# A change to a kernel

A Trainium2 kernel in Tile. Each change is traced through the code before it is run; then its result is given, and at the end why.

## The reference

~~~python
import jax, jax.numpy as jnp
from jax import lax
import numpy as np
D_MODEL = 2048
BATCH = 1
SEQ = 256
DEPTH = 2
N_MIXERS = 2
N_A_LAYERS = (DEPTH + 1) // 2
N_B_LAYERS = DEPTH // 2
BRANCH_WIDTH = D_MODEL
SGU_CHUNK = 128
SGU_GROUPS = 16
SGU_GROUP_WIDTH = BRANCH_WIDTH // SGU_GROUPS
MOBA_HEADS = 16
MOBA_HEAD_DIM = BRANCH_WIDTH // MOBA_HEADS
MOBA_BLOCK = 256
MOBA_TOP_K = 3
MOBA_Q_CHUNK = 16
PLE_DIM = 256
LN_EPS = 1e-5
DEEPNORM_ALPHA = (2 * DEPTH) ** 0.25
DEEPNORM_BETA = (8 * DEPTH) ** -0.25
kernel_name = "hybrid_sgu_moba_deepnorm_ple"
def layer_norm(x, g, b):
    xf = x.astype(jnp.float32)
    mu = jnp.mean(xf, axis=-1, keepdims=True)
    var = jnp.mean(jnp.square(xf - mu), axis=-1, keepdims=True)
    y = (xf - mu) * lax.rsqrt(var + LN_EPS)
    return (y * g.astype(jnp.float32) + b.astype(jnp.float32)).astype(x.dtype)
def sgu_mixer(x, w_in, v_g, v_b, w_s, b_s):
    B, S, _ = x.shape
    W = BRANCH_WIDTH
    h = x @ w_in
    uv = jax.nn.gelu(h[..., :2 * W])
    z = h[..., 2 * W:]
    u, v = uv[..., :W], uv[..., W:]
    v = layer_norm(v, v_g, v_b)
    nc = S // SGU_CHUNK
    v = v.reshape(B, nc, SGU_CHUNK, SGU_GROUPS, SGU_GROUP_WIDTH)
    causal = jnp.tril(jnp.ones((SGU_CHUNK, SGU_CHUNK), dtype=bool))
    w_causal = jnp.where(causal[None], w_s, jnp.zeros_like(w_s))
    s = jnp.einsum('gts,bnsgc->bntgc', w_causal, v) + b_s.T[None, None, :, :, None]
    s = s.reshape(B, S, W)
    return u * s * jax.nn.silu(z)
def moba_mixer(x, w_in):
    B, S, _ = x.shape
    H, hd, BLK, QC = MOBA_HEADS, MOBA_HEAD_DIM, MOBA_BLOCK, MOBA_Q_CHUNK
    h = x @ w_in
    q, k, v, z = jnp.split(h, 4, axis=-1)
    def heads(t):
        return t.reshape(B, S, H, hd).transpose(0, 2, 1, 3)
    q = heads(q) * (hd ** -0.5)
    k, v = heads(k), heads(v)
    nb = -(-S // BLK)
    pad = ((0, 0), (0, 0), (0, nb * BLK - S), (0, 0))
    k_blocks = jnp.pad(k, pad).reshape(B, H, nb, BLK, hd)
    v_blocks = jnp.pad(v, pad).reshape(B, H, nb, BLK, hd)
    k_mean = jnp.mean(k_blocks, axis=3)
    n_sel = min(MOBA_TOP_K, nb)
    blk_ids = jnp.arange(nb)
    b_ix = jnp.arange(B)[:, None, None, None]
    h_ix = jnp.arange(H)[None, :, None, None]
    neg_inf = jnp.float32(-jnp.inf)
    def chunk(c):
        q0 = c * QC
        qc = lax.dynamic_slice_in_dim(q, q0, QC, axis=2)
        own = q0 // BLK
        gate = jnp.einsum('bhqd,bhnd->bhqn', qc, k_mean).astype(jnp.float32)
        gate = jnp.where((blk_ids < own)[None, None, None, :], gate, neg_inf)
        _, idx = lax.top_k(gate, n_sel)
        slot_valid = jnp.repeat(jnp.arange(n_sel) < own, BLK)
        k_sel = k_blocks[b_ix, h_ix, idx].reshape(B, H, QC, n_sel * BLK, hd)
        v_sel = v_blocks[b_ix, h_ix, idx].reshape(B, H, QC, n_sel * BLK, hd)
        s_sel = jnp.einsum('bhqd,bhqkd->bhqk', qc, k_sel).astype(jnp.float32)
        s_sel = jnp.where(slot_valid[None, None, None, :], s_sel, neg_inf)
        k_own = lax.dynamic_slice_in_dim(k_blocks, own, 1, axis=2)[:, :, 0]
        v_own = lax.dynamic_slice_in_dim(v_blocks, own, 1, axis=2)[:, :, 0]
        s_own = jnp.einsum('bhqd,bhkd->bhqk', qc, k_own).astype(jnp.float32)
        q_pos = q0 + jnp.arange(QC)
        k_pos = own * BLK + jnp.arange(BLK)
        s_own = jnp.where((k_pos[None, :] <= q_pos[:, None])[None, None], s_own, neg_inf)
        probs = jax.nn.softmax(jnp.concatenate([s_sel, s_own], axis=-1), axis=-1).astype(v.dtype)
        o = jnp.einsum('bhqk,bhqkd->bhqd', probs[..., :n_sel * BLK], v_sel)
        o = o + jnp.einsum('bhqk,bhkd->bhqd', probs[..., n_sel * BLK:], v_own)
        return o
    out = lax.map(chunk, jnp.arange(S // QC))
    out = out.transpose(1, 0, 3, 2, 4).reshape(B, S, H * hd)
    return out * jax.nn.silu(z)
def setup_inputs(seed: int = 0) -> dict:
    key = jax.random.key(seed)
    ks = jax.random.split(key, 14)
    D, W = D_MODEL, BRANCH_WIDTH
    f32 = jnp.float32
    x = jax.random.normal(ks[0], (BATCH, SEQ, D), f32)
    p = jax.random.normal(ks[1], (DEPTH, BATCH, SEQ, PLE_DIM), f32)
    w_in_a = jax.random.normal(ks[2], (N_A_LAYERS, D, 3 * W), f32) * D ** -0.5
    sgu_norm_g = 1.0 + 0.05 * jax.random.normal(ks[3], (N_A_LAYERS, W), f32)
    sgu_norm_b = 0.05 * jax.random.normal(ks[4], (N_A_LAYERS, W), f32)
    w_s = jax.random.normal(ks[5], (N_A_LAYERS, SGU_GROUPS, SGU_CHUNK, SGU_CHUNK), f32) * SGU_CHUNK ** -0.5
    b_s = 1.0 + 0.1 * jax.random.normal(ks[6], (N_A_LAYERS, SGU_GROUPS, SGU_CHUNK), f32)
    w_in_b = jax.random.normal(ks[7], (N_B_LAYERS, D, 4 * W), f32) * D ** -0.5
    w_out = jax.random.normal(ks[8], (DEPTH, W, D), f32) * (W ** -0.5 * DEEPNORM_BETA)
    ln_g = 1.0 + 0.05 * jax.random.normal(ks[9], (DEPTH, D), f32)
    ln_b = 0.05 * jax.random.normal(ks[10], (DEPTH, D), f32)
    w_ple_gate = jax.random.normal(ks[11], (DEPTH, D, D), f32) * D ** -0.5
    w_ple_proj = jax.random.normal(ks[12], (DEPTH, PLE_DIM, D), f32) * PLE_DIM ** -0.5
    return {"x": x, "p": p, "w_in_a": w_in_a, "sgu_norm_g": sgu_norm_g,
            "sgu_norm_b": sgu_norm_b, "w_s": w_s, "b_s": b_s, "w_in_b": w_in_b,
            "w_out": w_out, "ln_g": ln_g, "ln_b": ln_b,
            "w_ple_gate": w_ple_gate, "w_ple_proj": w_ple_proj}
def reference(x, p, w_in_a, sgu_norm_g, sgu_norm_b, w_s, b_s, w_in_b,
              w_out, ln_g, ln_b, w_ple_gate, w_ple_proj):
    for i in range(DEPTH):
        j = i // N_MIXERS
        if i % N_MIXERS == 0:
            y = sgu_mixer(x, w_in_a[j], sgu_norm_g[j], sgu_norm_b[j], w_s[j], b_s[j])
        else:
            y = moba_mixer(x, w_in_b[j])
        y = y @ w_out[i]
        x = layer_norm(DEEPNORM_ALPHA * x + y, ln_g[i], ln_b[i])
        x = x + jax.nn.sigmoid(x @ w_ple_gate[i]) * (p[i] @ w_ple_proj[i])
    return x
_drawn_inputs = setup_inputs
def setup_inputs(seed=0):
    import zlib
    import numpy as np
    out = dict(_drawn_inputs(seed))
    spreads = {}
    factors = {'sgu_norm_g': 23.188, 'sgu_norm_b': 22.864, 'b_s': 5.06}
    for name, (base, spread) in spreads.items():
        noise = np.random.default_rng([zlib.crc32(name.encode()), seed]).standard_normal(out[name].shape)
        drawn = base * np.exp(spread * noise) if base else spread * noise
        out[name] = __import__('jax').numpy.asarray(drawn.astype(out[name].dtype))
    for name, factor in factors.items():
        out[name] = (out[name] * factor).astype(out[name].dtype)
    return out
~~~

## The kernel

This version passes the check below.

~~~python
from contextlib import ExitStack
import concourse.bass as bass
import concourse.tile as tile
from concourse import mybir
from concourse._compat import with_exitstack
from concourse.masks import make_identity
F32 = mybir.dt.float32
F32R = mybir.dt.float32r
AF = mybir.ActivationFunctionType
ALU = mybir.AluOpType
P = 128
D = 2048
S = 256
KT = D // P
NM = S // P
NS = D // 512
PLE = 256
DEPTH = 2
EPS = 1e-5
ALPHA = (2 * DEPTH) ** 0.25
HD = 128
QK_SCALE = HD ** -0.5
MASKED = -3.0e38
AHEAD = 2
WARM = 8
PP_AHEAD = (1, 2)
PP_BEFORE = 3
PP_MID = 5
PARTS = 2
NT4 = 21
NT2 = 18
def f32(ap):
    return ap.bitcast(F32)
@with_exitstack
def decoder_trunk(ctx: ExitStack, tc: tile.TileContext, xT, pT, wv_a, wu_a, wz_a, w_sT, b_s,
                  wv_b, wqkz_b, w_out, w_gate, w_proj, cols, out):
    nc = tc.nc
    consts = ctx.enter_context(tc.tile_pool(name="consts", bufs=1))
    wpool = ctx.enter_context(tc.tile_pool(name="wpool", bufs=3))
    act = ctx.enter_context(tc.tile_pool(name="act", bufs=1))
    small = ctx.enter_context(tc.tile_pool(name="small", bufs=4))
    psum = ctx.enter_context(tc.tile_pool(name="psum", bufs=8, space=bass.MemoryType.PSUM))
    def t2(name):
        return act.tile([P, 512], F32, name=name, tag="t2", bufs=NT2)
    def t4(name):
        return act.tile([P, 1024], F32R, name=name, tag="t4", bufs=NT4)
    def bank(name):
        return psum.tile([P, 512], F32, name=name, tag="bank", bufs=8)
    def in2(t):
        return t.rearrange("p (i s) -> p i s", i=2)
    def split(src, n="s", g=2):
        t = t4(n).rearrange("p (g h s) -> p g h s", g=g, h=2)
        src = src.rearrange("p (g s) -> p g s", g=g)
        nc.scalar.activation(t[:, :, 0, :], src, AF.Copy)
        nc.vector.tensor_sub(t[:, :, 1, :], src, f32(t[:, :, 0, :]))
        return t
    def of_two(t):
        return [t[:, i] for i in range(2)]
    chunks = [wv_a[k] for k in range(KT)] + [wu_a[f] for f in range(KT)] + [wz_a[f] for f in range(KT)]
    for i in range(DEPTH):
        if i == 1:
            chunks += [wv_b[h, c] for h in range(2) for c in range(KT // 2)]
            chunks += [wqkz_b[j * KT + h] for h in range(KT) for j in range(2)]
            chunks += [wqkz_b[2 * KT + f] for f in range(KT)]
        chunks += [w_out[i, f] for f in range(KT)]
        chunks += [w_proj[i, h] for h in range(2)]
        chunks += [w_gate[i, f] for f in range(KT)]
    ready = []
    taken = [0]
    def load_weights():
        src = chunks[len(ready)]
        hi = wpool.tile([P, D], F32R, name="wh", tag="wh")
        lo = wpool.tile([P, D], F32R, name="wl", tag="wl")
        parts = 4 if len(ready) < 3 else PARTS
        n = D // parts
        for i in range(parts):
            c = slice(i * n, (i + 1) * n)
            raw = wpool.tile([P, D // PARTS], F32, name="wr", tag="wr", bufs=4)[:, 0:n]
            nc.sync.dma_start(raw, src[:, c])
            nc.scalar.activation(hi[:, c], raw, AF.Copy)
            nc.vector.tensor_sub(lo[:, c], raw, f32(hi[:, c]))
        ready.append((hi, lo))
    def weights(ahead=AHEAD):
        while len(ready) < min(taken[0] + 1 + ahead, len(chunks)):
            load_weights()
        taken[0] += 1
        hl, ready[taken[0] - 1] = ready[taken[0] - 1], None
        return hl
    ident = consts.tile([P, P], F32, name="ident")
    make_identity(nc, ident)
    ones = consts.tile([P, P], F32R, name="ones")
    nc.gpsimd.memset(f32(ones), 1.0)
    avg = consts.tile([P, P], F32R, name="avg")
    nc.gpsimd.memset(f32(avg), 1.0 / D)
    half = consts.tile([P, NM], F32, name="half")
    nc.gpsimd.memset(half, -0.5)
    col = consts.tile([P, 6, KT], F32, name="col")
    nc.gpsimd.dma_start(col, cols)
    causal = consts.tile([P, 3, P], F32, name="causal")
    nc.gpsimd.memset(causal, 0.0)
    for b in (0, 2):
        nc.gpsimd.affine_select(out=causal[:, b, :], in_=causal[:, b, :], pattern=[[-1, P]],
                                compare_op=ALU.is_ge, fill=MASKED, base=0, channel_multiplier=1)
    later = []
    def at(units, f, *args):
        later.append([units, f, args])
    def tick():
        due = [t for t in later if t[0] <= 1]
        later[:] = [[n - 1, f, a] for n, f, a in later if n > 1]
        for _, f, a in due:
            f(*a)
    def column_units(n, xs, step=KT):
        ps = [bank("f") for _ in range(n)]
        ws_ = []
        for k0 in range(0, KT, step):
            for u in range(n):
                if k0 == 0:
                    ws_.append([t.rearrange("p (k c) -> p k c", k=KT) for t in weights()])
                wh, wl = ws_[u]
                for k in range(k0, k0 + step):
                    hh = (ps[u], wh[:, k, :], xs[k].rearrange("p h s -> p (h s)"))
                    lh = (ps[u][:, 0:S], wl[:, k, :], xs[k][:, 0, :])
                    for j, m in enumerate((hh, lh) if k < KT - 1 else (lh, hh)):
                        nc.tensor.matmul(*m, start=k == 0 and j == 0, stop=k == KT - 1 and j == 1,
                                         skip_group_check=True)
                if k0 + step == KT:
                    tick()
        return ps
    def halves_sum(o, ps):
        nc.scalar.activation(o, ps[:, 0:S], AF.Copy)
        nc.vector.tensor_add(o, o, ps[:, S:2 * S])
    def row_unit(banks, ks, xs, order=None):
        NN = len(banks[0])
        wh, wl = (t.rearrange("p (k n c) -> p k n c", k=len(ks), n=NN) for t in weights())
        def three(i, m, ns):
            k = ks[i]
            c = slice(m * P, (m + 1) * P)
            xh, xl = xs[k][:, 0, c], xs[k][:, 1, c]
            for n in ns:
                nc.tensor.matmul(banks[m][n], xh, wh[:, i, n, :], start=k == 0, stop=False)
                nc.tensor.matmul(banks[m][n], xh, wl[:, i, n, :], start=False, stop=False)
            for n in ns:
                nc.tensor.matmul(banks[m][n], xl, wh[:, i, n, :], start=False, stop=k == KT - 1)
        if order:
            for m, n in order:
                for i in range(len(ks)):
                    three(i, m, [n])
        else:
            for i in range(len(ks)):
                for m in range(NM):
                    three(i, m, range(NN))
        tick()
    warm = bank("warm")
    for _ in range(WARM):
        nc.tensor.matmul(warm[:, 0:P], ident, ident, start=True, stop=True)
    xs = [None] * KT
    def load_x(k):
        raw = t2("xr")
        nc.sync.dma_start(in2(raw), xT[:, k:k + 2, :])
        xs[k:k + 2] = of_two(split(raw, "x"))
    ws, bs, q4 = [None] * 4, [None] * 4, [None] * 4
    def load_mixing(j):
        raw = t2("wsr")
        c = slice(j * 512, (j + 1) * 512)
        nc.sync.dma_start(raw, w_sT[:, c])
        nc.gpsimd.affine_select(out=raw, in_=raw, pattern=[[0, 4], [1, P]], compare_op=ALU.is_ge,
                                fill=0.0, base=0, channel_multiplier=-1)
        ws[j] = split(raw, "ws", 4)
        bs[j] = t2("bs")
        nc.sync.dma_start(bs[j], b_s[c].partition_broadcast(P))
    def mixing_bias(j):
        rp = bank("rs")
        rp4 = rp.rearrange("p (g t) -> p g t", g=4)
        nc.tensor.matmul(rp4, ones, ws[j][:, :, 0, :], start=True, stop=False)
        nc.tensor.matmul(rp4, ones, ws[j][:, :, 1, :], start=False, stop=True)
        q4[j] = t2("q4")
        for i in range(4):
            c = slice(i * P, (i + 1) * P)
            nc.vector.scalar_tensor_tensor(q4[j][:, c], rp[:, c], col[:, 1, 4 * j + i:4 * j + i + 1],
                                           bs[j][:, c], op0=ALU.mult, op1=ALU.add)
    load_x(0)
    for j in range(4):
        at(5 + 2 * j, load_mixing, j)
    vb = [[bank("v") for _ in range(NS)] for _ in range(NM)]
    for k in range(KT):
        row_unit(vb, (k,), xs, [(m, n) for m in range(NM) for n in range(NS)] if k == KT - 1 else None)
        if k % 2 == 0 and k + 2 < KT:
            load_x(k + 2)
    v = [[None] * NS for _ in range(NM)]
    vst = small.tile([P, NM, NS, 6], F32, name="vst")
    vmv = small.tile([P, NM, 2], F32, name="vmv")
    vs = [[None] * NS for _ in range(NM)]
    for m in range(NM):
        for n in range(NS):
            v[m][n] = t2("v")
            nc.scalar.activation(v[m][n], vb[m][n], AF.Gelu_apprx_tanh)
            nc.vector.bn_stats(vst[:, m, n, :], v[m][n])
        nc.vector.bn_aggr(vmv[:, m, :], vst[:, m])
    vrs = small.tile([P, NM], F32, name="vrs")
    nc.vector.tensor_scalar(vrs, vmv[:, :, 1], EPS, None, op0=ALU.add)
    nc.gpsimd.tensor_tensor(vrs, vrs, half, op=ALU.pow)
    def norm_v(n):
        for m in range(NM):
            nc.vector.tensor_scalar(v[m][n], v[m][n], vmv[:, m, 0:1], vrs[:, m:m + 1],
                                    op0=ALU.subtract, op1=ALU.mult)
            vs[m][n] = split(v[m][n], "vn", 1)[:, 0]
    us = [None] * (KT // 2)
    def spatial(f):
        s = t2("s")
        for i in range(2):
            g = 2 * f + i
            sp = bank("sp").rearrange("p (m h t) -> p m h t", m=NM, h=2)
            w = ws[g // 4][:, g % 4]
            for m in range(NM):
                vh, vl = (vs[m][g // 4][:, j, (g % 4) * P:(g % 4 + 1) * P] for j in range(2))
                nc.tensor.matmul(sp[:, m], vh, w, start=True, stop=False, skip_group_check=True)
                nc.tensor.matmul(sp[:, m, 0, :], vl, w[:, 0, :], start=False, stop=True,
                                 skip_group_check=True)
            q = q4[g // 4][:, (g % 4) * P:(g % 4 + 1) * P]
            o = s[:, i * S:(i + 1) * S].rearrange("p (m t) -> p m t", m=NM)
            nc.vector.scalar_tensor_tensor(o, sp[:, :, 0, :], col[:, 0, g:g + 1],
                                           q[:, None, :].to_broadcast([P, NM, P]), op0=ALU.mult, op1=ALU.add)
            nc.vector.scalar_tensor_tensor(o, sp[:, :, 1, :], col[:, 0, g:g + 1], o,
                                           op0=ALU.mult, op1=ALU.add)
        nc.vector.tensor_mul(us[f], us[f], s)
    def feature_pairs(emit, xs, first=1):
        for j in range(KT // 2):
            t = t2("fp")
            ps = []
            if j == 0 and first > 1:
                ps = column_units(2, xs, first)
            for i in range(2):
                b = ps[i] if ps else column_units(1, xs)[0]
                halves_sum(t[:, i * S:(i + 1) * S], b)
            emit(j, t)
    for n in range(NS):
        at(2 * n + 1, norm_v, n)
        at(2 * n + 2, mixing_bias, n)
    for f in range(KT // 2):
        at(2 * f + 5, spatial, f)
    def gelu_u(j, t):
        nc.scalar.activation(t, t, AF.Gelu_apprx_tanh)
        us[j] = t
    feature_pairs(gelu_u, xs)
    def gated(o):
        br = []
        def emit(j, t):
            nc.scalar.activation(t, t, AF.Silu)
            nc.vector.tensor_mul(t, t, o[j])
            br.extend(of_two(split(t, "b")))
        feature_pairs(emit, xs)
        return br
    br = gated(us)
    def after(i, br, R):
        ps_ = t2("pr")
        nc.sync.dma_start(in2(ps_), pT[i])
        pk = of_two(split(ps_, "p"))
        acc = t2("acc")
        sd, sq = acc[:, 0:S], acc[:, S:2 * S]
        def rows(f):
            return R[f // 2][:, (f % 2) * S:(f % 2 + 1) * S]
        def residual(f, ps):
            r = rows(f)
            nc.vector.scalar_tensor_tensor(r, r, ALPHA, ps[:, 0:S], op0=ALU.mult, op1=ALU.add)
            nc.vector.tensor_add(r, r, ps[:, S:2 * S])
        def center(f, q):
            nc.vector.tensor_sub(rows(f), rows(f), shift)
            nc.scalar.activation(q, rows(f), AF.Square)
        def gather(f):
            q = t2("q")[:, 0:S]
            center(f, sq if f == 0 else q)
            if f == 0:
                nc.vector.tensor_copy(sd, rows(0))
            else:
                nc.vector.tensor_add(sd, sd, rows(f))
                nc.vector.tensor_add(sq, sq, q)
        acc0 = t2("acc0")
        c0 = acc0[:, 0:S]
        shift = acc0[:, S:2 * S]
        H = KT // 2
        for f in range(H):
            if f % 2 == 0:
                pair_ = column_units(2, br, 8) if f == 0 else None
            ps = pair_[f] if f < 2 else column_units(1, br)[0]
            residual(f, ps)
            if f == 1:
                nc.vector.tensor_add(c0, rows(0), rows(1))
            elif f:
                nc.vector.tensor_add(c0, c0, rows(f))
        ch = t4("ch")
        nc.scalar.activation(ch[:, 0:S], c0, AF.Copy)
        nc.vector.tensor_sub(ch[:, S:2 * S], c0, f32(ch[:, 0:S]))
        for f in range(H, KT):
            ps = column_units(1, br)[0]
            if f == H:
                cb = bank("cb")
                nc.tensor.matmul(cb[:, 0:S], avg, ch[:, 0:S], start=True, stop=False)
                nc.tensor.matmul(cb[:, 0:S], avg, ch[:, S:2 * S], start=False, stop=True)
                nc.scalar.activation(shift, cb[:, 0:S], AF.Copy, scale=2.0)
            residual(f, ps)
            if f < KT - 1:
                gather(f - H)
                if f == KT - 2:
                    gather(H - 1)
                gather(f)
        q = t2("q")[:, 0:S]
        center(KT - 1, q)
        ah = split(acc, "ah", 1)[:, 0]
        dh = t4("dh").rearrange("p (h d s) -> p h d s", h=2, d=2)
        for d, src in enumerate((rows(KT - 1), q)):
            nc.scalar.activation(dh[:, 0, d, :], src, AF.Copy)
            nc.vector.tensor_sub(dh[:, 1, d, :], src, f32(dh[:, 0, d, :]))
        pp = []
        wp = []
        def embed(j):
            if j % 4 == 0:
                wp[:] = [t.rearrange("p (k c) -> p k c", k=2) for t in weights(PP_AHEAD[j // 4])]
            wh, wl = wp
            ps = bank("pp")
            for u in range(2):
                o = ps[:, u * S:(u + 1) * S]
                c = slice(((2 * j + u) % 8) * P, ((2 * j + u) % 8 + 1) * P)
                for k in range(2):
                    nc.tensor.matmul(o, wh[:, k, c], pk[k][:, 0, :], start=k == 0, stop=False)
                    nc.tensor.matmul(o, wh[:, k, c], pk[k][:, 1, :], start=False, stop=False)
                    nc.tensor.matmul(o, wl[:, k, c], pk[k][:, 0, :], start=False, stop=k == 1)
            pp.append(t2("pp"))
            nc.scalar.activation(pp[j], ps, AF.Copy)
        st = bank("st")
        for j in range(PP_BEFORE):
            embed(j)
        nc.tensor.matmul(st, avg, ah[:, 0, :], start=True, stop=False)
        nc.tensor.matmul(st, avg, ah[:, 1, :], start=False, stop=False)
        for h in range(2):
            nc.tensor.matmul(st, avg, dh[:, h].rearrange("p d s -> p (d s)"), start=False, stop=h == 1)
        mr = t2("mr")
        mu, var = mr[:, 0:S], mr[:, S:2 * S]
        nc.scalar.activation(mu, st[:, 0:S], AF.Copy)
        nc.scalar.activation(var, mu, AF.Square)
        nc.vector.scalar_tensor_tensor(var, st[:, S:2 * S], EPS, var, op0=ALU.add, op1=ALU.subtract)
        rv = small.tile([P, NM], F32, name="rv")
        diag = t2("diag")[:, 0:S]
        for m in range(NM):
            c = slice(m * P, (m + 1) * P)
            nc.vector.scalar_tensor_tensor(diag[:, c], var[:, c], 1.0, ident, op0=ALU.mult, op1=ALU.mult,
                                           accum_out=rv[:, m:m + 1])
        nc.gpsimd.tensor_tensor(rv, rv, half, op=ALU.pow)
        for m in range(NM):
            nc.vector.tensor_scalar(diag[:, m * P:(m + 1) * P], ident, rv[:, m:m + 1], None, op0=ALU.mult)
        for j in range(PP_BEFORE, PP_MID):
            embed(j)
        rb = bank("rb")
        nc.tensor.matmul(rb[:, 0:S], f32(ones), diag, start=True, stop=True)
        rstd = rb[:, 0:S]
        gcol, bcol = 2 + 2 * i, 3 + 2 * i
        xn = []
        def norm_pair(j):
            r2 = in2(R[j])
            nc.vector.tensor_sub(r2, r2, mu[:, None, :].to_broadcast([P, 2, S]))
            nc.vector.tensor_mul(r2, r2, rstd[:, None, :].to_broadcast([P, 2, S]))
            for u in range(2):
                k = 2 * j + u
                nc.scalar.activation(r2[:, u, :], r2[:, u, :], AF.Identity, scale=col[:, gcol, k:k + 1],
                                     bias=col[:, bcol, k:k + 1])
            xn.extend(of_two(split(R[j], "xn")))
        for j in range(KT // 2):
            norm_pair(j)
            if PP_MID + j < KT // 2:
                embed(PP_MID + j)
        xo = []
        def emit(j, t):
            for c in ([slice(0, 512)] if i < DEPTH - 1 else [slice(0, S), slice(S, 2 * S)]):
                nc.scalar.activation(t[:, c], t[:, c], AF.Sigmoid)
                nc.vector.tensor_mul(t[:, c], t[:, c], pp[j][:, c])
                nc.vector.tensor_add(R[j][:, c], R[j][:, c], t[:, c])
            if i < DEPTH - 1:
                xo.extend(of_two(split(R[j], "x2")))
            else:
                for u in range(2):
                    nc.sync.dma_start(out[(2 * j + u) * P:(2 * j + u + 1) * P, :], R[j][:, u * S:(u + 1) * S])
        feature_pairs(emit, xn, 4)
        return xo
    x0 = [t2("x0") for _ in range(KT // 2)]
    for j in range(KT // 2):
        nc.sync.dma_start(in2(x0[j]), xT[:, 2 * j:2 * j + 2, :])
    xs = after(0, br, x0)
    vk = [[None] * NS for _ in range(NM)]
    order = [(m, n) for m in range(NM) for n in range(2)]
    for h in range(2):
        banks = [[bank("y") for _ in range(2)] for _ in range(NM)]
        for c in range(KT // 2):
            row_unit(banks, (2 * c, 2 * c + 1), xs, order if c == KT // 2 - 1 else None)
        for m, n in order:
            vk[m][2 * h + n] = split(banks[m][n], "vk", 1)[:, 0]
    oT = [None] * (KT // 2)
    blocks = (slice(0, P), slice(P, 3 * P))
    w3 = slice(0, 3 * P)
    def scores(h, qk):
        qh, ql = qk[:, 0, 0, :], qk[:, 0, 1, :]
        kh, kl = qk[:, 1, 0, :], qk[:, 1, 1, :]
        c0, c1 = slice(0, P), slice(P, S)
        sc = bank("sc")
        o = sc.rearrange("p (a b) -> p a b", b=P)[:, 0:4:3, :]
        nc.tensor.matmul(o, qh[:, c0], qk[:, 1, :, c0], start=True, stop=False, skip_group_check=True)
        nc.tensor.matmul(sc[:, c0], ql[:, c0], kh[:, c0], start=False, stop=True, skip_group_check=True)
        o = sc[:, blocks[1]]
        nc.tensor.matmul(o, qh[:, c1], kh, start=True, stop=False, skip_group_check=True)
        nc.tensor.matmul(o, qh[:, c1], kl, start=False, stop=False, skip_group_check=True)
        nc.tensor.matmul(o, ql[:, c1], kh, start=False, stop=True, skip_group_check=True)
        s = t2("sm")
        nc.vector.tensor_add(s[:, w3], sc[:, w3], causal.rearrange("p a b -> p (a b)"))
        nc.vector.tensor_add(s[:, c0], s[:, c0], sc[:, 3 * P:4 * P])
        mx = small.tile([P, NM], F32, name="mx")
        sm = small.tile([P, NM], F32, name="sum")
        for m in range(NM):
            nc.vector.tensor_reduce(mx[:, m:m + 1], s[:, blocks[m]], axis=mybir.AxisListType.X, op=ALU.max)
        nc.vector.tensor_scalar(mx, mx, -QK_SCALE, None, op0=ALU.mult)
        for m in range(NM):
            nc.scalar.activation(s[:, blocks[m]], s[:, blocks[m]], AF.Exp, scale=QK_SCALE,
                                 bias=mx[:, m:m + 1], accum_out=sm[:, m:m + 1])
        nc.vector.reciprocal(sm, sm)
        for m in range(NM):
            nc.vector.tensor_scalar(s[:, blocks[m]], s[:, blocks[m]], sm[:, m:m + 1], None, op0=ALU.mult)
        at(2, probs, h, s)
    def probs(h, s):
        tp = bank("pt")
        for b in range(3):
            nc.tensor.transpose(tp[:, b * P:(b + 1) * P], s[:, b * P:(b + 1) * P], ident)
        p = t4("pb").rearrange("p (h s) -> p h s", h=2)
        nc.scalar.activation(p[:, 0, w3], tp[:, w3], AF.Copy)
        nc.vector.tensor_sub(p[:, 1, w3], tp[:, w3], f32(p[:, 0, w3]))
        at(1, values, h, p)
    def values(h, p):
        ov = bank("ov")
        hc = slice((h % 4) * HD, (h % 4 + 1) * HD)
        c0, c1 = slice(0, S), slice(2 * P, 3 * P)
        vh, vl = (vk[0][h // 4][:, j, hc] for j in range(2))
        nc.tensor.matmul(ov[:, 0:S], vh, p[:, 0, c0], start=True, stop=False, skip_group_check=True)
        nc.tensor.matmul(ov[:, 0:S], vh, p[:, 1, c0], start=False, stop=False, skip_group_check=True)
        nc.tensor.matmul(ov[:, 0:S], vl, p[:, 0, c0], start=False, stop=True, skip_group_check=True)
        vh, vl = (vk[1][h // 4][:, j, hc] for j in range(2))
        nc.tensor.matmul(ov[:, S:2 * S].rearrange("p (h s) -> p h s", h=2), vh, p[:, :, c1],
                         start=True, stop=False, skip_group_check=True)
        nc.tensor.matmul(ov[:, S:S + P], vl, p[:, 0, c1], start=False, stop=True, skip_group_check=True)
        if h % 2 == 0:
            oT[h // 2] = t2("o")
        o = oT[h // 2][:, (h % 2) * S:(h % 2 + 1) * S]
        nc.scalar.activation(o, ov[:, 0:S], AF.Copy)
        for a in (2, 3):
            nc.vector.tensor_add(o[:, P:S], o[:, P:S], ov[:, a * P:(a + 1) * P])
    def head(h, t):
        at(1, scores, h, split(t, "qk"))
    for h in range(KT):
        t = t2("qk")
        for j in range(2):
            halves_sum(t[:, j * S:(j + 1) * S], column_units(1, xs)[0])
        head(h, t)
    br = gated(oT)
    after(1, br, x0)
def kernel(x, p, w_in_a, sgu_norm_g, sgu_norm_b, w_s, b_s, w_in_b, w_out, ln_g, ln_b,
           w_ple_gate, w_ple_proj):
    import numpy as np
    import concourse.bacc as bacc
    from concourse.bass_utils import run_bass_kernel_spmd
    def lay(a):
        return np.ascontiguousarray(np.asarray(a))
    def by_column(w):
        w = np.asarray(w)
        return lay(w.reshape(w.shape[0] // P, P, w.shape[1] // P, P).transpose(2, 1, 0, 3)).reshape(
            w.shape[1] // P, P, -1)
    def by_half(w):
        w = np.asarray(w)
        return lay(w.reshape(w.shape[0] // (2 * P), 2, P, 2, D // 2).transpose(3, 0, 2, 1, 4)).reshape(
            2, w.shape[0] // (2 * P), P, D)
    x, p, w_in_a, w_in_b = (np.asarray(a) for a in (x, p, w_in_a, w_in_b))
    wa, wb = w_in_a[0], w_in_b[0]
    def tiles_of(a):
        a = np.asarray(a)
        return a.reshape(-1, KT, P).transpose(2, 0, 1)
    ln_g, ln_b = np.asarray(ln_g), np.asarray(ln_b)
    vecs = np.stack([np.asarray(sgu_norm_g)[0], np.asarray(sgu_norm_b)[0], ln_g[0], ln_b[0], ln_g[1], ln_b[1]])
    arrays = {
        "xT": lay(x[0].T.reshape(KT, P, S).transpose(1, 0, 2)),
        "pT": lay(p[:, 0].transpose(0, 2, 1).reshape(DEPTH, PLE // P, P, S).transpose(0, 2, 1, 3)),
        "wv_a": lay(wa[:, D:2 * D].reshape(KT, P, D)),
        "wu_a": by_column(wa[:, :D]),
        "wz_a": by_column(wa[:, 2 * D:]),
        "w_sT": lay(np.asarray(w_s)[0].transpose(2, 0, 1).reshape(P, KT * P)),
        "b_s": lay(np.asarray(b_s)[0].reshape(-1)),
        "wv_b": by_half(wb[:, 2 * D:3 * D]),
        "wqkz_b": by_column(np.concatenate([wb[:, :2 * D], wb[:, 3 * D:]], axis=1)),
        "w_out": np.stack([by_column(w) for w in np.asarray(w_out)]),
        "w_gate": np.stack([by_column(w) for w in np.asarray(w_ple_gate)]),
        "w_proj": np.stack([by_half(w)[:, 0] for w in np.asarray(w_ple_proj)]),
        "cols": lay(tiles_of(vecs)),
    }
    nc = bacc.Bacc("TRN2", target_bir_lowering=False, num_devices=1)
    args = [nc.dram_tensor(f"in_{k}", a.shape, mybir.dt.from_np(a.dtype), kind="ExternalInput").ap()
            for k, a in arrays.items()]
    o = nc.dram_tensor("out", (D, S), F32, kind="ExternalOutput").ap()
    with tile.TileContext(nc) as tc:
        decoder_trunk(tc, *args, o)
    r = run_bass_kernel_spmd(nc, [{f"in_{k}": a for k, a in arrays.items()}], core_ids=[0])
    return lay(r.results[0]["out"].T).reshape(1, S, D)
~~~

## The check

Each version is built for the chip and then run in the instruction-level simulator with its race detector on. The run must end, and the outputs must be finite and agree with the reference within bounds. A version can fail by a data race, a semaphore race, a deadlock, NaN or inf, wrong values, a read of memory that it has not written, or a refusal by the build. The simulator fills memory that was never written with NaN and refuses most reads of bytes that still belong to an earlier tile. Tile gives a tile its slot at its first write; tiles of one tag take their slots in the order in which the code first writes them, while other ready work may be reordered; a deadlock over slots is found when the kernel is built.

## Change 1, to the kernel above

~~~diff
--- before.py
+++ after.py
@@ -24,8 +24,8 @@
 AHEAD = 2
 WARM = 8
 PP_AHEAD = (1, 2)
-PP_BEFORE = 3
-PP_MID = 5
+PP_MID = 2
+ON_POOL = (2, 4, 6)
 PARTS = 2
 NT4 = 21
 NT2 = 18
@@ -109,7 +109,7 @@
         later[:] = [[n - 1, f, a] for n, f, a in later if n > 1]
         for _, f, a in due:
             f(*a)
-    def column_units(n, xs, step=KT):
+    def column_units(n, xs, step=KT, joined=False):
         ps = [bank("f") for _ in range(n)]
         ws_ = []
         for k0 in range(0, KT, step):
@@ -118,11 +118,15 @@
                     ws_.append([t.rearrange("p (k c) -> p k c", k=KT) for t in weights()])
                 wh, wl = ws_[u]
                 for k in range(k0, k0 + step):
-                    hh = (ps[u], wh[:, k, :], xs[k].rearrange("p h s -> p (h s)"))
                     lh = (ps[u][:, 0:S], wl[:, k, :], xs[k][:, 0, :])
-                    for j, m in enumerate((hh, lh) if k < KT - 1 else (lh, hh)):
-                        nc.tensor.matmul(*m, start=k == 0 and j == 0, stop=k == KT - 1 and j == 1,
-                                         skip_group_check=True)
+                    if joined:
+                        ms = [(ps[u][:, 0:S], wh[:, k, :], xs[k][:, h, :]) for h in range(2)] + [lh]
+                    else:
+                        ms = [(ps[u], wh[:, k, :], xs[k].rearrange("p h s -> p (h s)"))]
+                        ms.insert(k < KT - 1, lh)
+                    for j, m in enumerate(ms):
+                        nc.tensor.matmul(*m, start=k == 0 and j == 0,
+                                         stop=k == KT - 1 and j == len(ms) - 1, skip_group_check=True)
                 if k0 + step == KT:
                     tick()
         return ps
@@ -223,8 +227,8 @@
             nc.vector.scalar_tensor_tensor(o, sp[:, :, 1, :], col[:, 0, g:g + 1], o,
                                            op0=ALU.mult, op1=ALU.add)
         nc.vector.tensor_mul(us[f], us[f], s)
-    def feature_pairs(emit, xs, first=1):
-        for j in range(KT // 2):
+    def feature_pairs(emit, xs, first=1, n=KT // 2):
+        for j in range(n):
             t = t2("fp")
             ps = []
             if j == 0 and first > 1:
@@ -259,30 +263,27 @@
         sd, sq = acc[:, 0:S], acc[:, S:2 * S]
         def rows(f):
             return R[f // 2][:, (f % 2) * S:(f % 2 + 1) * S]
-        def residual(f, ps):
-            r = rows(f)
-            nc.vector.scalar_tensor_tensor(r, r, ALPHA, ps[:, 0:S], op0=ALU.mult, op1=ALU.add)
-            nc.vector.tensor_add(r, r, ps[:, S:2 * S])
-        def center(f, q):
-            nc.vector.tensor_sub(rows(f), rows(f), shift)
-            nc.scalar.activation(q, rows(f), AF.Square)
-        def gather(f):
-            q = t2("q")[:, 0:S]
-            center(f, sq if f == 0 else q)
-            if f == 0:
-                nc.vector.tensor_copy(sd, rows(0))
-            else:
-                nc.vector.tensor_add(sd, sd, rows(f))
-                nc.vector.tensor_add(sq, sq, q)
         acc0 = t2("acc0")
         c0 = acc0[:, 0:S]
         shift = acc0[:, S:2 * S]
         H = KT // 2
+        def square(f, q):
+            nc.scalar.activation(q, rows(f), AF.Square)
+        def gather(f):
+            if f == 0:
+                square(f, sq)
+                nc.vector.tensor_copy(sd, rows(0))
+            else:
+                q = t2("q")[:, 0:S]
+                square(f, q)
+                nc.vector.tensor_add(sd, sd, rows(f))
+                nc.vector.tensor_add(sq, sq, q)
+        first = column_units(2, br, 8)
         for f in range(H):
-            if f % 2 == 0:
-                pair_ = column_units(2, br, 8) if f == 0 else None
-            ps = pair_[f] if f < 2 else column_units(1, br)[0]
-            residual(f, ps)
+            ps = first[f] if f < 2 else column_units(1, br)[0]
+            r = rows(f)
+            nc.vector.scalar_tensor_tensor(r, r, ALPHA, ps[:, 0:S], op0=ALU.mult, op1=ALU.add)
+            nc.vector.tensor_add(r, r, ps[:, S:2 * S])
             if f == 1:
                 nc.vector.tensor_add(c0, rows(0), rows(1))
             elif f:
@@ -291,25 +292,44 @@
         nc.scalar.activation(ch[:, 0:S], c0, AF.Copy)
         nc.vector.tensor_sub(ch[:, S:2 * S], c0, f32(ch[:, 0:S]))
         for f in range(H, KT):
-            ps = column_units(1, br)[0]
+            last = f == KT - 1
+            ps = column_units(1, br, joined=last)[0]
             if f == H:
                 cb = bank("cb")
                 nc.tensor.matmul(cb[:, 0:S], avg, ch[:, 0:S], start=True, stop=False)
                 nc.tensor.matmul(cb[:, 0:S], avg, ch[:, S:2 * S], start=False, stop=True)
                 nc.scalar.activation(shift, cb[:, 0:S], AF.Copy, scale=2.0)
-            residual(f, ps)
-            if f < KT - 1:
-                gather(f - H)
-                if f == KT - 2:
-                    gather(H - 1)
-                gather(f)
+            r = rows(f)
+            if f == H:
+                nc.vector.scalar_tensor_tensor(r, r, ALPHA, shift, op0=ALU.mult, op1=ALU.subtract)
+            nc.vector.tensor_add(r, r, ps[:, 0:S])
+            if not last:
+                nc.vector.tensor_add(r, r, ps[:, S:2 * S])
+                n = rows(f + 1)
+                nc.vector.scalar_tensor_tensor(n, n, ALPHA, shift, op0=ALU.mult, op1=ALU.subtract)
+                for o in ([f - H, f] if f < KT - 2 else [f - H, H - 1, f]):
+                    if o < H:
+                        nc.vector.tensor_sub(rows(o), rows(o), shift)
+                    gather(o)
         q = t2("q")[:, 0:S]
-        center(KT - 1, q)
-        ah = split(acc, "ah", 1)[:, 0]
-        dh = t4("dh").rearrange("p (h d s) -> p h d s", h=2, d=2)
-        for d, src in enumerate((rows(KT - 1), q)):
-            nc.scalar.activation(dh[:, 0, d, :], src, AF.Copy)
-            nc.vector.tensor_sub(dh[:, 1, d, :], src, f32(dh[:, 0, d, :]))
+        square(KT - 1, q)
+        st, rb = bank("st"), bank("rb")
+        for j, (d_, q_) in enumerate(((sd, sq), (rows(KT - 1), q))):
+            for u, src in enumerate((d_, q_)):
+                for m in range(NM):
+                    nc.tensor.matmul(st[:, 2 * m + u:2 * m + u + 1], src[:, m * P:(m + 1) * P], f32(avg[:, 0:1]),
+                                     start=j == 0, stop=j == 1, skip_group_check=True)
+            nc.tensor.matmul(rb[:, 0:S], f32(avg), d_, start=j == 0, stop=j == 1)
+        mu = t2("mu")[:, 0:S]
+        nc.scalar.activation(mu, rb[:, 0:S], AF.Copy)
+        st2 = st[:, 0:2 * NM].rearrange("p (m u) -> p m u", u=2)
+        rv = small.tile([P, NM], F32, name="rv")
+        nc.scalar.activation(rv, st2[:, :, 0], AF.Square)
+        nc.vector.scalar_tensor_tensor(rv, st2[:, :, 1], EPS, rv, op0=ALU.add, op1=ALU.subtract)
+        nc.gpsimd.tensor_tensor(rv, rv, half, op=ALU.pow)
+        diag = t2("diag")[:, 0:S]
+        for m in range(NM):
+            nc.vector.tensor_scalar(diag[:, m * P:(m + 1) * P], ident, rv[:, m:m + 1], None, op0=ALU.mult)
         pp = []
         wp = []
         def embed(j):
@@ -326,60 +346,51 @@
                     nc.tensor.matmul(o, wl[:, k, c], pk[k][:, 0, :], start=False, stop=k == 1)
             pp.append(t2("pp"))
             nc.scalar.activation(pp[j], ps, AF.Copy)
-        st = bank("st")
-        for j in range(PP_BEFORE):
+        for j in range(PP_MID):
             embed(j)
-        nc.tensor.matmul(st, avg, ah[:, 0, :], start=True, stop=False)
-        nc.tensor.matmul(st, avg, ah[:, 1, :], start=False, stop=False)
-        for h in range(2):
-            nc.tensor.matmul(st, avg, dh[:, h].rearrange("p d s -> p (d s)"), start=False, stop=h == 1)
-        mr = t2("mr")
-        mu, var = mr[:, 0:S], mr[:, S:2 * S]
-        nc.scalar.activation(mu, st[:, 0:S], AF.Copy)
-        nc.scalar.activation(var, mu, AF.Square)
-        nc.vector.scalar_tensor_tensor(var, st[:, S:2 * S], EPS, var, op0=ALU.add, op1=ALU.subtract)
-        rv = small.tile([P, NM], F32, name="rv")
-        diag = t2("diag")[:, 0:S]
-        for m in range(NM):
-            c = slice(m * P, (m + 1) * P)
-            nc.vector.scalar_tensor_tensor(diag[:, c], var[:, c], 1.0, ident, op0=ALU.mult, op1=ALU.mult,
-                                           accum_out=rv[:, m:m + 1])
-        nc.gpsimd.tensor_tensor(rv, rv, half, op=ALU.pow)
-        for m in range(NM):
-            nc.vector.tensor_scalar(diag[:, m * P:(m + 1) * P], ident, rv[:, m:m + 1], None, op0=ALU.mult)
-        for j in range(PP_BEFORE, PP_MID):
-            embed(j)
-        rb = bank("rb")
-        nc.tensor.matmul(rb[:, 0:S], f32(ones), diag, start=True, stop=True)
-        rstd = rb[:, 0:S]
-        gcol, bcol = 2 + 2 * i, 3 + 2 * i
+        nc.tensor.matmul(rb[:, S:2 * S], f32(ones), diag, start=True, stop=True, skip_group_check=True)
+        rstd = rb[:, S:2 * S]
+        gcol, bcol = col[:, 2 + 2 * i], col[:, 3 + 2 * i]
         xn = []
         def norm_pair(j):
             r2 = in2(R[j])
-            nc.vector.tensor_sub(r2, r2, mu[:, None, :].to_broadcast([P, 2, S]))
-            nc.vector.tensor_mul(r2, r2, rstd[:, None, :].to_broadcast([P, 2, S]))
+            (nc.gpsimd if j in ON_POOL else nc.vector).tensor_sub(r2, r2, mu[:, None, :].to_broadcast([P, 2, S]))
+            t = t4("xn").rearrange("p (g h s) -> p g h s", g=2, h=2)
             for u in range(2):
                 k = 2 * j + u
-                nc.scalar.activation(r2[:, u, :], r2[:, u, :], AF.Identity, scale=col[:, gcol, k:k + 1],
-                                     bias=col[:, bcol, k:k + 1])
-            xn.extend(of_two(split(R[j], "xn")))
+                g, b = gcol[:, k:k + 1], bcol[:, k:k + 1]
+                nc.vector.scalar_tensor_tensor(r2[:, u, :], r2[:, u, :], g, rstd, op0=ALU.mult, op1=ALU.mult)
+                nc.scalar.activation(t[:, u, 0, :], r2[:, u, :], AF.Identity, bias=b)
+                nc.vector.scalar_tensor_tensor(t[:, u, 1, :], r2[:, u, :], b, f32(t[:, u, 0, :]),
+                                               op0=ALU.add, op1=ALU.subtract)
+            xn.extend(of_two(t))
         for j in range(KT // 2):
             norm_pair(j)
             if PP_MID + j < KT // 2:
                 embed(PP_MID + j)
         xo = []
         def emit(j, t):
-            for c in ([slice(0, 512)] if i < DEPTH - 1 else [slice(0, S), slice(S, 2 * S)]):
-                nc.scalar.activation(t[:, c], t[:, c], AF.Sigmoid)
-                nc.vector.tensor_mul(t[:, c], t[:, c], pp[j][:, c])
-                nc.vector.tensor_add(R[j][:, c], R[j][:, c], t[:, c])
+            nc.scalar.activation(t, t, AF.Sigmoid)
+            nc.vector.tensor_mul(t, t, pp[j])
+            for u in range(2):
+                finish(2 * j + u, t[:, u * S:(u + 1) * S])
             if i < DEPTH - 1:
                 xo.extend(of_two(split(R[j], "x2")))
-            else:
-                for u in range(2):
-                    nc.sync.dma_start(out[(2 * j + u) * P:(2 * j + u + 1) * P, :], R[j][:, u * S:(u + 1) * S])
-        feature_pairs(emit, xn, 4)
-        return xo
+        def finish(f, t):
+            r = rows(f)
+            nc.vector.scalar_tensor_tensor(r, r, bcol[:, f:f + 1], t, op0=ALU.add, op1=ALU.add)
+            if i == DEPTH - 1:
+                nc.sync.dma_start(out[f * P:(f + 1) * P, :], r)
+        if i < DEPTH - 1:
+            feature_pairs(emit, xn, 4)
+            return xo
+        feature_pairs(emit, xn, 4, KT // 2 - 1)
+        for f in (KT - 2, KT - 1):
+            ps = column_units(1, xn, joined=True)[0][:, 0:S]
+            t = t2("sg")[:, 0:S]
+            nc.scalar.activation(t, ps, AF.Sigmoid)
+            nc.vector.tensor_mul(t, t, pp[f // 2][:, (f % 2) * S:(f % 2 + 1) * S])
+            finish(f, t)
     x0 = [t2("x0") for _ in range(KT // 2)]
     for j in range(KT // 2):
         nc.sync.dma_start(in2(x0[j]), xT[:, 2 * j:2 * j + 2, :])
~~~

### Trace

1. Hunks in order.
- Constants: `PP_BEFORE` goes, `PP_MID` becomes 2, `ON_POOL = (2, 4, 6)` is new.
- `column_units`: a `joined` mode with three matmuls per k into `ps[u][:, 0:S]`; the plain order is rebuilt with `ms.insert`.
- `feature_pairs`: trip count `n`.
- `after`, first half: `residual` and `center` are inlined; `gather` allocates tag `t2` only for f > 0.
- Second half: `shift` is folded into rows 8..15 in advance; unit 15 is joined; `ah` and `dh` (tag `t4`) go; bank `st` gets single-column groups, bank `rb` gets the mean; new `mu`, `rv`, `diag`.
- Tail: `rstd` moves to `rb[:, S:2*S]`; `norm_pair` is rewritten, partly on GpSimd; the bias add moves to `finish`; the last layer's units 14 and 15 are joined.

2. `column_units`, plain. For k = 0..14, `ms.insert(True, lh)` gives (hh, lh); for k = 15, index 0 gives (lh, hh), the old order. Joined: k = 0, j = 0 carries `start=True` on columns 0:256, and the other 47 matmuls add there: wh·xh + wh·xl + wl·xh. Columns 256:512 stay unwritten. Are they read? For f = 15, `if not last:` guards `ps[:, S:2 * S]`; the tail slices `[0][:, 0:S]`. No unwritten read.

3. Residual and shift, H = 8. f = 0..7: r = ALPHA·r + both halves, and `c0` sums them. f = 8: ScalarE writes `shift`, then r8 = ALPHA·r8 − shift + halves; row 9 gets ALPHA·n − shift; o runs over [0, 8]. f = 11: o = [3, 11], row 12 prepared. f = 13: [5, 13]. f = 14: [6, 7, 14], row 15 prepared. f = 15: one add. Each row is scaled once and shifted once; `gather(0)` writes `sq` and `sd` before any add to them. `sd` and `sq` hold rows 0..14, and row 15 and `q` stay separate.

4. Bank `st`, by hand. All outputs have 128 partitions and lie in one 2 KiB bank. Column is `2*m + u`, flags are `start=j == 0, stop=j == 1`. The Trainium skill, "PSUM — Partial Sum Buffer", states that matmuls start and complete in program order, that a first-flagged matmul clears the written-bits (not the data) of the whole bank on the quadrants it writes, and that an unflagged one adds where the bit is set and overwrites where it is clear.
- j=0, u=0, m=0: clear, write col 0; bits {0}.
- j=0, u=0, m=1: clear, write col 2; bits {2}.
- j=0, u=1, m=0: clear, write col 1; bits {1}.
- j=0, u=1, m=1: clear, write col 3; bits {3}.
- The matmul into `rb` is in another live bank and leaves these bits alone.
- j=1: col 0, col 2 and col 1 find the bit clear and overwrite; col 3 finds it set and adds.

Does anything restore the bits between j=0 and j=1? No matmul writes `st` in between. `skip_group_check=True` is on these matmuls, and by its name it turns off the group check rather than changing flags. The simulator follows the bits. So col 0 and col 2 hold only row tile 15's sum / 2048, col 1 only row tile 15's squares / 2048, and col 3 the full E[d²].

5. Follow that into `rv`. `st2[:, :, 0]` is cols 0 and 2, `st2[:, :, 1]` cols 1 and 3. For m = 0 (tokens 0..127): rv = Q/2048 + EPS − (Σ/2048)², with Q and Σ over 128 features only. That is about 1/16 of the true variance. Can it go negative and give NaN in `pow`? By Cauchy–Schwarz Σ² ≤ 128·Q, so (Σ/2048)² ≤ Q/32768, one sixteenth of Q/2048. It stays positive, and rstd is about 4 times too large. For m = 1: full E[d²] minus a partial mean squared, positive by the same bound, and close to right since `shift` makes the mean of d small. Finite, wrong for tokens 0..127.

6. Does the 4× factor overflow later? Layer 1 inputs for those tokens are roughly 4 times larger, scores about 16 times. The softmax subtracts the row maximum through `bias=mx`, so exponents are ≤ 0 and the sum is at least about 1. `MASKED` plus a score of thousands remains near −3e38, finite; scaled by 0.088 it gives exp → 0. Silu and Sigmoid see arguments of tens at most. The output layer repeats the fault, so `out` for half of the tokens is off by a factor near 4: far outside any bound, and finite.

7. Bank `rb`. Mean group: `start=j == 0` on columns 0:256, one group, two matmuls, sum complete. ScalarE copies it to `mu`. The later `start=True` matmul into columns 256:512 clears bits only, and nothing accumulates on 0:256 afterwards. TensorE write against the ScalarE read of the same bank: both are accesses to one tile, which Tile serializes per bank across engines; the write also depends on `diag`. `rstd` is read only by VectorE afterwards.

8. Operands. `f32(avg[:, 0:1])` is a 128×1 fp32 moving operand against an fp32 128×128 stationary slice; both sides have one dtype, and the output is one fp32 column at a 4-byte offset. The builder's checks on a width of 1 are not among the printed lines. `scalar_tensor_tensor(rv, st2[:, :, 1], EPS, rv)` and the `rstd` product each take one PSUM input, within the limit of one. The GpSimd `tensor_sub` reads `R[j]` and `mu`; `mu = t2("mu")` is SBUF, so the rule against GpSimd on PSUM is met. Its GpSimd predecessor is the `pow` on `rv`, a different tile.

9. Norm algebra. r2 = (d − mu)·g·rstd; hi = round(r2 + b); lo = (r2 + b) − hi, so `xn` includes the bias. `R` lacks b until `finish` computes (r + b) + t, after the split reads that Tile orders first. Layer 0 splits `R[j]` after both `finish` calls. Layer 1: pairs j = 0..6 cover rows 0..13, then f = 14, 15 use `pp[7]`; all 16 row blocks reach `out`.

10. Weights and slots. Embeds: j = 0, 1 first, then 2..7 inside the loop for j = 0..5; `weights` is taken at j = 0 and 4, between the 16 `w_out` and 16 gate chunks (14 + 2 in layer 1). Tag `t2`, 18 slots, in the norm phase: 8 `x0` + up to 8 `pp` + `mu` = 17, with `diag` released after the `rstd` matmul, at which point only 2 `pp` exist; `fp` takes the 18th, as `mr` plus 16 did before. Tag `t4` loses two tiles. Banks: `st`, `rb`, `pp` and unit banks remain under 8; `rb` is released after `norm_pair(7)`, which needs no later allocation. No cycle appears.

11. Weighing. The build is expected to succeed, the width-1 fp32 matmul being the one unproven point; no race, unwritten read or slot cycle was found. The cleared bits in `st` (step 4) are certain on every schedule and are met in layer 0; steps 5 and 6 show the result stays finite. The forecast is a completed run with wrong values.

Verdict before the run: it gives wrong values (chance of passing: 4 in 100).

### Result

The version gave wrong values.

~~~text
output 0 (1, 256, 2048): relative error 2.151e+00 (under 2e-2 is asked for); farthest at (0, 103, 444): 18.425731658935547 for 2.6793148517608643
~~~

## Trying a fix

Step 4 found this fault: four `start=j == 0` matmuls in bank `st` clear one another's bits. The message's farthest point, token 103, 18.43 for 2.68, fits step 5's half m = 0, tokens 0 to 127. A repair must leave one clear per bank.

~~~diff
--- before.py
+++ after.py
@@ -319,5 +319,5 @@
                 for m in range(NM):
                     nc.tensor.matmul(st[:, 2 * m + u:2 * m + u + 1], src[:, m * P:(m + 1) * P], f32(avg[:, 0:1]),
-                                     start=j == 0, stop=j == 1, skip_group_check=True)
+                                     start=j == 0 and u == 0 and m == 0, stop=j == 1, skip_group_check=True)
             nc.tensor.matmul(rb[:, 0:S], f32(avg), d_, start=j == 0, stop=j == 1)
         mu = t2("mu")[:, 0:S]
~~~

The matmul into column 0 clears the whole bank once. Columns 2, 1 and 3 then find clear bits and overwrite, and all four j = 1 matmuls find set bits and add. The patch needs that first matmul to stay ahead of the rest; it reads `sd`, whose last add precedes that of `sq`, so this is expected. No tile or slot count changes. A second fault in the rewritten normalization could still show, but steps 3, 7 and 9 recount correctly. Chance of passing: 88 in 100.

The patched version passed the check.

The run confirms that with one clear in `st` the outputs are finite and within bounds; it was not run on a chip. The patch cures the fault and keeps the single-column groups and their order. The reason given for the first matmul staying ahead covers only part of it: the matmul into column 2 reads `sd` too, so the last adds do not order those two. What keeps column 0 first there is that the code issues it first and the queue keeps that order, which the passing run bears out for the schedule built. "A repair must leave one clear per bank" is too strict: `rb` keeps two, since its mean group is complete before the second, and closing each `st` group before opening the next would also serve.

## Why change 1 failed

The rule is from the Trainium skill, "PSUM — Partial Sum Buffer": groups open at once in one bank and quadrant may share it in disjoint columns if only the first matmul issued there has `first_mm`. Before the change each `st` matmul covered the whole bank, in one group with one `start=True`. By that page a chip gives the same wrong numbers, with no error.

The trace in hindsight. Step 4 decided it, by running the written-bits of `st` column by column; step 5 placed the damage in tokens 0..127.

Step 10 is false in "`fp` takes the 18th": `mu` is last read in `norm_pair(7)`, and `fp` is first written after gate matmuls that read `xn` of that pair, so the two are not live together; with either one the count is 8 + 8 + 1 = 17.

Step 4 read `skip_group_check` by its name, and step 8 left the width-1 fp32 matmul to unprinted builder checks; the completed runs show that the build accepts both. The finite output settles the NaN doubt of steps 5 and 6. No second fault was named, and the patched version showed none.

Two smaller slips changed nothing. Step 1 calls `rv` and `diag` new, though the kernel before the change allocates both. Step 8 names the `pow` as the GpSimd predecessor of the `tensor_sub`, which holds for j = 2 alone: before j = 4 and j = 6 stands the `tensor_sub` of the earlier pair, which writes another `R[j]`.

To carry over. When a change packs several accumulation groups into different columns of one PSUM bank and interleaves them, list the written-bits after each `start=True` matmul: only the first matmul issued in that bank and quadrant may carry it while another group is still open.
